# A change to a kernel

A Trainium2 kernel in raw Bass. Each change is traced through the code before it is run; then its result is given, and at the end why.

## The inputs

From the reference program:

~~~python
D_MODEL = 1024
BATCH = 1
SEQ = 2048
DEPTH = 1
D_MIX = D_MODEL
DN_WIDTH = D_MIX // 2
DN_HEADS = 4
DN_HEAD_DIM = DN_WIDTH // DN_HEADS
DN_CONV = 4
DN_CHUNK = 64
CF_WIDTH = D_MIX - DN_WIDTH
CF_KERNEL = 31
IN_COLS = 4 * DN_WIDTH + 2 * DN_HEADS + 2 * CF_WIDTH
N_GROUPS = 8
EXPERTS_PER_GROUP = 8
N_EXPERTS = N_GROUPS * EXPERTS_PER_GROUP
TOP_K = 2
D_EXPERT = D_MODEL // 2
MOE_BLOCK = 128
EPS = 1e-6
N_MOD = 6
kernel_name = "hybrid_deltanet_conformer_hmoe_block"
F32 = jnp.float32
_drawn_inputs = setup_inputs
def setup_inputs(seed: int = 0) -> dict:
    key = jax.random.key(seed)
    ks = jax.random.split(key, 32)
    L, D = DEPTH, D_MODEL
    nrm = lambda k, shape, s: jax.random.normal(k, shape, F32) * s
    gain = lambda k, shape: 1.0 + 0.02 * jax.random.normal(k, shape, F32)
    dt = jnp.exp(jax.random.uniform(ks[7], (L, DN_HEADS), F32) * (math.log(0.1) - math.log(1e-3)) + math.log(1e-3))
    return {
        "x": nrm(ks[0], (BATCH, SEQ, D), 1.0),
        "c": nrm(ks[1], (BATCH, D), 1.0),
        "w_ada": nrm(ks[2], (L, D, N_MOD * D), 0.5 * D ** -0.5),
        "b_ada": nrm(ks[3], (L, N_MOD * D), 0.02),
        "norm_pre_mix": gain(ks[4], (L, D)),
        "norm_post_mix": gain(ks[5], (L, D)),
        "w_in": nrm(ks[6], (L, D, IN_COLS), D ** -0.5),
        "dn_conv_w": nrm(ks[8], (L, DN_CONV, 3 * DN_WIDTH), DN_CONV ** -0.5),
        "dn_a_log": jnp.log(jax.random.uniform(ks[9], (L, DN_HEADS), F32, 1.0, 16.0)),
        "dn_dt_bias": dt + jnp.log(-jnp.expm1(-dt)),
        "dn_norm_w": gain(ks[10], (L, DN_HEAD_DIM)),
        "cf_pw1_b": nrm(ks[11], (L, 2 * CF_WIDTH), 0.02),
        "cf_dw_w": nrm(ks[12], (L, CF_KERNEL, CF_WIDTH), CF_KERNEL ** -0.5),
        "cf_dw_b": nrm(ks[13], (L, CF_WIDTH), 0.02),
        "cf_ln_w": gain(ks[14], (L, CF_WIDTH)),
        "cf_ln_b": nrm(ks[15], (L, CF_WIDTH), 0.02),
        "w_out": nrm(ks[16], (L, D_MIX, D), D_MIX ** -0.5),
        "norm_pre_ffn": gain(ks[17], (L, D)),
        "norm_post_ffn": gain(ks[18], (L, D)),
        "w_router_group": nrm(ks[19], (L, D, N_GROUPS), D ** -0.5),
        "b_router_group": nrm(ks[20], (L, N_GROUPS), 0.01),
        "w_router_expert": nrm(ks[21], (L, D, N_EXPERTS), D ** -0.5),
        "b_router_expert": nrm(ks[22], (L, N_EXPERTS), 0.01),
        "w_gate": nrm(ks[23], (L, N_EXPERTS, D, D_EXPERT), D ** -0.5),
        "w_up": nrm(ks[24], (L, N_EXPERTS, D, D_EXPERT), D ** -0.5),
        "w_down": nrm(ks[25], (L, N_EXPERTS, D_EXPERT, D), D_EXPERT ** -0.5),
    }
def setup_inputs(seed=0):
    import zlib
    import numpy as np
    out = dict(_drawn_inputs(seed))
    spreads = {}
    factors = {'cf_ln_b': 2.693, 'norm_post_ffn': 8.0, 'b_router_expert': 2.887}
    for name, (base, spread) in spreads.items():
        noise = np.random.default_rng([zlib.crc32(name.encode()), seed]).standard_normal(out[name].shape)
        drawn = base * np.exp(spread * noise) if base else spread * noise
        out[name] = __import__('jax').numpy.asarray(drawn.astype(out[name].dtype))
    for name, factor in factors.items():
        out[name] = (out[name] * factor).astype(out[name].dtype)
    return out
~~~

## The kernel

This version passes the check below. Parts that the changes do not touch are left out, as marked.

~~~python
from contextlib import ExitStack
import numpy as np
import concourse.bass as bass
from concourse import mybir
from concourse.alu_op_type import AluOpType as ALU
P = 128
SEQ, D = 2048, 1024
NCH = SEQ // P
KD = D // P
HEADS, HD = 4, 128
DNW = HEADS * HD
CFW = D - DNW
CFG = CFW // P
DNT, CFT = 4, 31
QKVG = 3 * DNW // P
COL_Z, COL_BA, COL_CFA, COL_CFB = 3 * DNW, 4 * DNW, 4 * DNW + 2 * HEADS, 4 * DNW + 2 * HEADS + CFW
IN_COLS = COL_CFB + CFW
LEVELS = 7
# ... lines 19 to 21 left out
DE = 512
KE = DE // P
# ... lines 24 to 38 left out
CH_DWB = CH_CFW + CFG * CFT
CH_LNW, CH_LNB = CH_DWB + CFG, CH_DWB + 2 * CFG
CH_COLS = CH_DWB + 3 * CFG
C_ID, C_UI, C_US, C_LS, C_ONE, C_LV = 0, 1, 2, 3, 4, 5
# ... lines 43 to 51 left out
def build_setup(nc, ctx, t, dram):
    with ExitStack() as own:
# ... lines 54 to 86 left out
        def _(act):
# ... lines 88 to 99 left out
            act.dma_start(t.wout[:], dram["w_out"]).then_inc(w_in_loaded, 16)
# ... lines 101 to 124 left out
        def _(dve):
# ... lines 126 to 141 left out
            dve.tensor_copy(t.B1[:], cols[:, 0, :])
# ... lines 143 to 150 left out
def build_mixer(nc, t, dram):
    sems = []
    with ExitStack() as own:
# ... lines 154 to 158 left out
        xin = sb("xin", [P, D])
        junk = sb("junk", [P, D], BF16)
        hT = sb("hT", [P, KD, P])
        pre = sb("pre", [P, QKVG, DNT - 1 + P])
        cfpre = sb("cfpre", [P, CFG, CFT - 1 + P])
        cv = sb("cv", [P, QKVG, P])
        cvf = sb("cvf", [P, CFG, P])
        glut = sb("glut", [P, CFG, P])
        zg = sb("zg", [P, HEADS, HD])
# ... lines 168 to 174 stand in the diff
        kw, bv = sb("kw", [P, HEADS, HD]), sb("bv", [P, HEADS, HD])
        EU, KT, attnT = sb("EU", [P, HEADS, P]), sb("KT", [P, HEADS, P]), sb("attnT", [P, HEADS, P])
        Kl = [sb("Kl0", [P, HEADS, P]), sb("Kl1", [P, HEADS, P])]
# ... lines 178 to 180 left out
        lnsq = sq[:, 0:CFG, :]
        lnr = sb("lnr", [P, P])
        (ss0, rs0, ss1, rs1, ss2, rs2, v0, v1, v2) = (small[:, n:n + 1] for n in range(9))
# ... lines 184 to 196 left out
        pj = [ps("pj0_ps", [P, 4, P]), ps("pj1_ps", [P, 4, P])]
        misc = ps("misc_ps", [P, 512])
        b5, b6, b7 = (ps(f"dn{n}_ps", [P, HEADS, P]) for n in range(3))
        wideT = wide[:].rearrange("p (k c) -> p k c", k=KD)
        m_ssq, m_gate, m_ba = misc[:, 0:8], misc[:, 8:20], misc[:, 24:32]
        m_mean, m_var, m_lg = misc[:, 128:256], misc[:, 256:384], misc[:, 384:384 + NR]
        (x_loaded, x_ss, x_var, x_rstd, xn_ready, xnT_ps, hT_ready) = map(sem, (
            "x_loaded", "x_ss", "x_var", "x_rstd", "xn_ready", "xnT_ps", "hT_ready"))
        (cfa_ps, cfb_ps, q_ps, k_ps, v_ps, z_ps, ba_ps) = map(sem, (
            "cfa_ps", "cfb_ps", "q_ps", "k_ps", "v_ps", "z_ps", "ba_ps"))
        (cfa_evac, cfb_evac, q_evac, k_evac, v_evac, z_evac) = map(sem, (
# ... lines 208 to 210 left out
        (ba_biased, ba_neg, ba_exp, ba_ln, beta_den, softplus, g_ready, gU_ready, dec_ps, gates_ps,
         dec_exp, gates_exp, EU_ready, nbe_ready) = map(sem, (
            "ba_biased", "ba_neg", "ba_exp", "ba_ln", "beta_den", "softplus", "g_ready", "gU_ready",
            "dec_ps", "gates_ps", "dec_exp", "gates_exp", "EU_ready", "nbe_ready"))
        (qkv_act, qk_sq, kv_ps, ssq_ps, ssn_ready, rqk_ready, khat_ready, bv_ready, kw_ready, kdec_ready,
         khatT_ps, khatT_ready, kk_ps, attn_ps, KT_ready, attnT_ready) = map(sem, (
# ... lines 217 to 221 left out
        (wT_ps, nwT_ready, oS_ps, vn_ps, vn_ready, oa_ps, dS_ps, S_decayed, S_ready, o_step, o_ss, o_rs,
         o_gated, oT_ps, oT_ready) = map(sem, (
            "wT_ps", "nwT_ready", "oS_ps", "vn_ps", "vn_ready", "oa_ps", "dS_ps", "S_decayed", "S_ready",
            "o_step", "o_ss", "o_rs", "o_gated", "oT_ps", "oT_ready"))
        (mean_ps, xc_ready, xc_sq, var_ps, lnr_var, lnr_ready, cfn_ready, cf_ready) = map(sem, (
            "mean_ps", "xc_ready", "xc_sq", "var_ps", "lnr_var", "lnr_ready", "cfn_ready", "cf_ready"))
        (xr_loaded, mix_ps, mix_ss, mix_var, mix_rstd, mix_normed, x1_ready, x1_ss, x1_var, x1_rstd,
         h2n_ready, x1_out, h2n_out, h2T_ps, h2T_ready, lg_ps, lg_ready, lg_out, pstep, consts_set) = map(sem, (
            "xr_loaded", "mix_ps", "mix_ss", "mix_var", "mix_rstd", "mix_normed", "x1_ready", "x1_ss",
            "x1_var", "x1_rstd", "h2n_ready", "x1_out", "h2n_out", "h2T_ps", "h2T_ready", "lg_ps",
            "lg_ready", "lg_out", "pool_step", "consts_set"))
        ident = t.cst[:, C_ID, :]
        xd = dram["x"].rearrange("(n p) d -> n p d", p=P)
        x1d = dram["x1"].rearrange("(n p) d -> n p d", p=P)
        h2d = dram["h2"].rearrange("(n p) d -> n p d", p=P)
        def chunk(ap, i):
            return ap[bass.ds(i, 1)].rearrange("o p d -> (o p) d")
        ITEMS = ((COL_CFA, 1, cfa_ps, v_evac, 0), (COL_CFB, 0, cfb_ps, z_evac, 0),
                 (0, 1, q_ps, cfa_evac, 1), (DNW, 0, k_ps, cfb_evac, 1), (2 * DNW, 1, v_ps, q_evac, 1))
        block = own.enter_context(nc.Block())
        @block.sync
        def _(sp):
            def load_x(j):
                sp.wait_ge(xnT_ps, j)
                sp.dma_start(xin[:], chunk(xd, j)).then_inc(x_loaded, 16)
            def load_xr(i):
                sp.wait_ge(x1_out, 16 * i)
                sp.wait_ge(x1_rstd, i)
                sp.wait_ge(h2n_ready, i)
                sp.dma_start(x1[:], chunk(xd, i)).then_inc(xr_loaded, 16)
            def stores(i):
# ... lines 253 to 255 left out
                sp.dma_start(chunk(h2d, i), h2n[:]).then_inc(h2n_out, 16)
                sp.wait_ge(lg_ready, i + 1)
                sp.dma_start(chunk(dram["lg"], i), lgs[:]).then_inc(lg_out, 16)
# ... lines 259 to 266 stand in the diff
                stores(i)
            sp.wait_ge(x1_out, 16 * NCH)
            sp.wait_ge(h2n_out, 16 * NCH)
            sp.wait_ge(lg_out, 16 * NCH)
        @block.tensor
# ... lines 272 to 280 stand in the diff
                    col, bank, written, reader, same = ITEMS[g // 4]
                    if g == 0:
                        pe.wait_ge(hT_ready, j + 1)
                    if g % 4 == 0:
                        pe.wait_ge(reader, j + same)
                    for k in range(KD):
                        mm = pe.matmul(pj[bank][:, g % 4, :], t.win[:, k, col + (g % 4) * P:col + (g % 4 + 1) * P],
                                       hT[:, k, :], start=(k == 0), stop=(k == KD - 1))
                    if g % 4 == 3:
                        mm.then_inc(written, 1)
            def project_z(j):
                pe.wait_ge(k_evac, j + 1)
                for k in range(KD):
                    mm = pe.matmul(pj[0][:].rearrange("p a b -> p (a b)"), hT[:, k, :], t.win[:, k, COL_Z:COL_Z + DNW],
# ... lines 295 to 300 stand in the diff
                mm.then_inc(ba_ps, 1)
            def decays(j):
                pe.wait_ge(gU_ready, j + 1)
                pe.wait_ge(oT_ready, j)
                pe.matmul(b7[:], t.cst[:, C_LS, :], gU[:], start=True, stop=True).then_inc(dec_ps, 1)
                pe.matmul(m_gate[:, 0:4], t.cst[:, C_UI, :], g4, start=True, stop=True)
                pe.matmul(m_gate[:, 4:8], t.cst[:, C_LS, :], g4, start=True, stop=True)
                pe.matmul(m_gate[:, 8:12], t.cst[:, C_ONE, :], g4, start=True, stop=True).then_inc(gates_ps, 1)
            def keys(i):
# ... lines 310 to 312 left out
                for h in range(HEADS):
                    pe.transpose(b5[:, h, :], qkvT[:, HEADS + h, :], ident)
                for h in range(HEADS):
# ... lines 316 to 322 stand in the diff
            def ln_mean(i):
                pe.wait_ge(cf_tap, CFT * (i + 1))
                pe.wait_ge(ssn_ready, i + 1)
                for g in range(CFG):
                    mm = pe.matmul(m_mean, t.cst[:, C_ONE, :], cvf[:, g, :], start=(g == 0), stop=(g == CFG - 1))
                mm.then_inc(mean_ps, 1)
            def ln_var(i):
                pe.wait_ge(xc_sq, i + 1)
                for g in range(CFG):
                    mm = pe.matmul(m_var, t.cst[:, C_ONE, :], lnsq[:, g, :], start=(g == 0), stop=(g == CFG - 1))
                mm.then_inc(var_ps, 1)
            def scores(i):
# ... lines 335 to 343 left out
            def level_p(i, l):
                pe.wait_ge(mask_done, i * LEVELS + l + 1)
                if l > 0:
                    pe.wait_ge(t_ready, i * (LEVELS - 1) + l)
# ... lines 348 to 352 left out
            def level_tn(i, l):
                pe.wait_ge(p_ready, i * LEVELS + l + 1)
                if l == 0:
                    pe.wait_ge(attnT_ready, i + 1)
                else:
                    pe.wait_ge(n_ready, i * LEVELS + l)
# ... lines 359 to 362 left out
                for h in range(HEADS):
                    mm = pe.matmul(b7[:, h, :], Pm[:, h, :], ident if l == 0 else N[:, h, :], start=True, stop=True)
                mm.then_inc(pn_ps, 1)
            def scan(i, j):
                pe.wait_ge(n_ready, LEVELS * (i + 1))
                pe.wait_ge(kw_ready, i + 1)
                for h in range(HEADS):
                    mm = pe.matmul(b5[:, h, :], kw[:, h, :], N[:, h, :], start=True, stop=True)
# ... lines 371 to 381 left out
                for h in range(HEADS):
                    mm = pe.matmul(b6[:, h, :], khat[:, h, :], vn[:, h, :], start=True, stop=True)
                mm.then_inc(dS_ps, 1)
                for h in range(HEADS):
                    mm = pe.matmul(b5[:, h, :], attnT[:, h, :], vn[:, h, :], start=True, stop=True)
                mm.then_inc(oa_ps, 1)
            def head_transposes(i):
                pe.wait_ge(o_gated, i + 1)
# ... lines 390 to 460 stand in the diff
                act.wait_ge(x_loaded, 16 * (j + 1))
                act.wait_ge(x_rstd, j)
                act.activation(junk[:], xin[:], ACT.Square, accum_out=ss0).then_inc(x_ss, 1)
            def front_hT(j):
# ... lines 465 to 479 stand in the diff
                    ins = act.activation(glut[:, g, :], pj[0][:, g, :], ACT.Tanh,
                                         bias=t.halfb[:, CFG + g:CFG + g + 1], scale=0.5)
                ins.then_inc(cfb_evac, 1)
            def front_qkv(j, n, written, evac):
                act.wait_ge(written, j + 1)
                if n == 0:
                    act.wait_ge(halo_dn, j + 1)
                bank = pj[1 - n % 2]
                act.copy(pre[:, 4 * n:4 * n + 4, DNT - 1:], bank[:]).then_inc(evac, 1)
            def front_z(j):
                act.wait_ge(z_ps, j + 1)
                act.wait_ge(o_gated, j)
                act.activation(zg[:], pj[0][:], ACT.Silu).then_inc(z_evac, 1)
            def front_gates(j):
                act.wait_ge(ba_neg, j + 1)
                act.wait_ge(beta_den, j)
                act.activation(e8, en, ACT.Exp).then_inc(ba_exp, 1)
                act.wait_ge(ba_exp, j + 1)
                act.activation(l4, e8[:, 4:8], ACT.Ln, bias=1.0).then_inc(ba_ln, 1)
            def front_decays(j):
                act.wait_ge(dec_ps, j + 1)
                act.wait_ge(attnT_ready, j)
                act.activation(EU[:], b7[:], ACT.Exp).then_inc(dec_exp, 1)
                act.wait_ge(gates_ps, j + 1)
                act.wait_ge(S_decayed, j)
                act.wait_ge(o_step, 2 * j)
                act.activation(ex, m_gate, ACT.Exp).then_inc(gates_exp, 1)
            def qkv(i):
                act.wait_ge(dn_tap, 12 * (i + 1))
# ... lines 509 to 516 stand in the diff
                act.copy(khatT[:], b5[:]).then_inc(khatT_ready, 1)
            def ln_square(i):
                act.wait_ge(xc_ready, i + 1)
                act.wait_ge(ssq_ps, i + 1)
                act.activation(lnsq, xc[:], ACT.Square).then_inc(xc_sq, 1)
            def ln_act(i):
                act.wait_ge(cfn_ready, i + 1)
                act.wait_ge(lg_ps, i)
                for g in range(CFG):
                    ins = act.activation(mixT[:, HEADS + g, :], xc[:, g, :], ACT.Silu,
                                         bias=t.chp[:, CH_LNB + g:CH_LNB + g + 1],
                                         scale=t.chp[:, CH_LNW + g:CH_LNW + g + 1])
                ins.then_inc(cf_ready, 1)
            def scan(i):
                act.wait_ge(wT_ps, i + 1)
                act.copy(nwT[:], b5[:]).then_inc(nwT_ready, 1)
                act.wait_ge(vn_ps, i + 1)
                act.copy(vn[:], b6[:]).then_inc(vn_ready, 1)
# ... lines 535 to 543 stand in the diff
                act.wait_ge(h2T_ps, i + 1)
                for k in range(KD):
# ... lines 546 to 588 stand in the diff
                pool.wait_ge(after, j + 1)
                pool.tensor_tensor(mid, src, eps_d, ALU.add).then_inc(var, 1)
                pool.wait_ge(var, j + 1)
                pool.tensor_tensor(dst, mid, hp[:, 0:1], ALU.pow).then_inc(done, 1)
            def front_rstd(j):
                pool.wait_ge(xn_ready, j)
                rsqrt_row(ss0, v0, rs0, x_ss, x_var, x_rstd, j)
            def front_z(j):
                pool.wait_ge(z_evac, j + 1)
                pool.tensor_tensor(zg[:], zg[:], over_heads(t.dnn[:], HEADS), ALU.mult).then_inc(z_ready, 1)
            def front_gU(j):
                pool.wait_ge(g_ready, j + 1)
                pool.wait_ge(p1_ps, LEVELS * j)
                pool.tensor_tensor(gU[:], over_heads(t.cst[:, C_UI, :], HEADS), over_cols(g4, P),
                                   ALU.mult).then_inc(gU_ready, 1)
            def front_EU(j):
                pool.wait_ge(dec_exp, j + 1)
                pool.tensor_tensor(EU[:], EU[:], over_heads(t.cst[:, C_UI, :], HEADS), ALU.mult).then_inc(EU_ready, 1)
            def keys(i):
                pool.wait_ge(ssn_ready, i + 1)
                pool.wait_ge(o_rs, i)
                pool.tensor_tensor(rqk, ssn, hp[:, 0:8], ALU.pow).then_inc(rqk_ready, 1)
                pool.wait_ge(khat_ready, i + 1)
                pool.wait_ge(nbe_ready, i + 1)
                pool.tensor_tensor(kw[:], khat[:], over_cols(nbe, P), ALU.mult).then_inc(kw_ready, 1)
            def key_decay(i):
                pool.wait_ge(khatT_ps, i + 1)
                pool.wait_ge(kw_ready, i + 1)
                pool.tensor_tensor(khat[:], khat[:], over_cols(ex[:, 4:8], P), ALU.mult).then_inc(kdec_ready, 1)
            def mask(i, l):
# ... lines 619 to 621 left out
                else:
                    pool.wait_ge(p1_ps, i * LEVELS + max(l - 1, 0))
                pool.tensor_tensor(Kl[l % 2][:], KT[:], over_heads(t.cst[:, C_LV + l, :], HEADS),
                                   ALU.mult).then_inc(mask_done, 1)
            def ln_rstd(i):
                pool.wait_ge(lnr_var, i + 1)
                pool.tensor_tensor(lnr[:], lnr[:], hp[:], ALU.pow).then_inc(lnr_ready, 1)
            def state(i):
                pool.wait_ge(vn_ps, i + 1)
                pool.wait_ge(oS_ps, i + 1)
                pool.tensor_tensor(S[:], S[:], over_cols(ex[:, 8:12], P), ALU.mult).then_inc(S_decayed, 1)
            def head_rstd(i):
# ... lines 634 to 645 left out
            pool.memset(eps_d, D * EPS)
            pool.memset(eps_hd2, HD * HD * EPS)
            pool.memset(S[:], 0.0)
# ... lines 649 to 687 stand in the diff
                dve.wait_ge(x_rstd, j + 1)
# ... lines 689 to 695 stand in the diff
                else:
                    dve.wait_ge(v_evac, j)
                    dve.wait_ge(dn_tap, 12 * j)
                    dve.tensor_copy(pre[:, :, 0:DNT - 1], pre[:, :, P:P + DNT - 1]).then_inc(halo_dn, 1)
                    dve.wait_ge(cf_tap, CFT * j)
                    dve.tensor_copy(cfpre[:, :, 0:CFT - 1], cfpre[:, :, P:P + CFT - 1]).then_inc(halo_cf, 1)
            def front_glu(j):
                dve.wait_ge(cfa_evac, j + 1)
                dve.wait_ge(cfb_evac, j + 1)
                dve.wait_ge(halo_cf, j + 1)
                new = cfpre[:, :, CFT - 1:]
                dve.scalar_tensor_tensor(new, glut[:], 1.0, new, ALU.add, ALU.mult).then_inc(glu_done, 1)
            def cf_rounds(j, first, last):
                for r in range(first, last):
# ... lines 710 to 713 left out
                    else:
                        dve.wait_ge(cf_tap, j * CFT + r)
                    for g in range(CFG):
                        w = t.chp[:, CH_CFW + g * CFT + r:CH_CFW + g * CFT + r + 1]
                        src = cfpre[:, g, r:r + P]
                        if r == 0:
                            ins = dve.tensor_scalar(cvf[:, g, :], src, w, t.chp[:, CH_DWB + g:CH_DWB + g + 1],
                                                    ALU.mult, ALU.add)
                        else:
                            ins = dve.scalar_tensor_tensor(cvf[:, g, :], src, w, cvf[:, g, :], ALU.mult, ALU.add)
                    ins.then_inc(cf_tap, 1)
            def dn_conv(j, n, evac):
# ... lines 726 to 731 stand in the diff
                        dve.wait_ge(dn_tap, j * 12 + n * DNT + r)
                    for g in range(4 * n, 4 * n + 4):
                        w = t.chp[:, CH_DNW + g * DNT + r:CH_DNW + g * DNT + r + 1]
                        src = pre[:, g, r:r + P]
                        if r == 0:
                            ins = dve.tensor_scalar(cv[:, g, :], src, w, None, ALU.mult)
                        else:
                            ins = dve.scalar_tensor_tensor(cv[:, g, :], src, w, cv[:, g, :], ALU.mult, ALU.add)
                    ins.then_inc(dn_tap, 1)
            def front_ba(j):
                dve.wait_ge(ba_ps, j + 1)
                dve.wait_ge(ba_exp, j)
                dve.tensor_tensor(bal, m_ba, t.babias[:], ALU.add).then_inc(ba_biased, 1)
                dve.wait_ge(ba_biased, j + 1)
                dve.tensor_scalar(en[:, 0:4], bal[:, 0:4], -1.0, None, ALU.mult)
                dve.scalar_tensor_tensor(en[:, 4:8], bal[:, 4:8], -1.0, bal[:, 4:8], ALU.mult, ALU.min).then_inc(ba_neg, 1)
            def front_g(j):
# ... lines 749 to 757 left out
            def front_nbe(j):
                dve.wait_ge(gates_exp, j + 1)
                dve.wait_ge(g_ready, j + 1)
                dve.scalar_tensor_tensor(nbe, beta, -1.0, ex[:, 0:4], ALU.mult, ALU.mult).then_inc(nbe_ready, 1)
            def keys(i):
                dve.wait_ge(ssq_ps, i + 1)
                dve.tensor_scalar(ssn, m_ssq, EPS, None, ALU.add).then_inc(ssn_ready, 1)
            def khats(i):
                dve.wait_ge(kv_ps, i + 1)
                dve.wait_ge(g_ready, i + 1)
                dve.tensor_tensor(bv[:], b6[:], over_cols(beta, P), ALU.mult).then_inc(bv_ready, 1)
                dve.wait_ge(rqk_ready, i + 1)
                dve.wait_ge(dS_ps, i)
                dve.tensor_tensor(khat[:], b5[:], over_cols(rqk[:, 4:8], P), ALU.mult).then_inc(khat_ready, 1)
            def ln_center(i):
                dve.wait_ge(mean_ps, i + 1)
                dve.wait_ge(cf_ready, i)
                dve.scalar_tensor_tensor(xc[:], over_heads(m_mean, CFG), -1.0 / CFW, cvf[:], ALU.mult,
                                         ALU.add).then_inc(xc_ready, 1)
            def ln_eps(i):
                dve.wait_ge(var_ps, i + 1)
                dve.wait_ge(cfn_ready, i)
                dve.tensor_scalar(lnr[:], m_var, 1.0 / CFW, EPS, ALU.mult, ALU.add).then_inc(lnr_var, 1)
            def ln_scale(i):
                dve.wait_ge(lnr_ready, i + 1)
                dve.wait_ge(xc_sq, i + 1)
                dve.tensor_tensor(xc[:], xc[:], over_heads(lnr[:], CFG), ALU.mult).then_inc(cfn_ready, 1)
            def scores(i):
# ... lines 786 to 792 left out
            def level_p(i, l):
                dve.wait_ge(p1_ps, i * LEVELS + l + 1)
# ... lines 795 to 797 left out
                else:
                    dve.wait_ge(pn_ps, i * LEVELS + l)
                dve.tensor_tensor(Pm[:], b5[:], over_cols(beta, P), ALU.mult).then_inc(p_ready, 1)
            def level_t(i, l):
                if l < LEVELS - 1:
                    dve.wait_ge(tp_ps, i * (LEVELS - 1) + l + 1)
                    if l == 0:
                        dve.wait_ge(o_ss, i)
                    else:
                        dve.wait_ge(t_ready, i * (LEVELS - 1) + l)
                    dve.tensor_tensor(T[:], over_heads(ident, HEADS) if l == 0 else T[:], b6[:],
                                      ALU.subtract).then_inc(t_ready, 1)
            def level_n(i, l):
                dve.wait_ge(pn_ps, i * LEVELS + l + 1)
                if l == 0:
                    dve.wait_ge(vn_ps, i)
                else:
                    dve.wait_ge(n_ready, i * LEVELS + l)
                dve.tensor_tensor(N[:], over_heads(ident, HEADS) if l == 0 else N[:], b7[:],
                                  ALU.subtract).then_inc(n_ready, 1)
            def output(i):
                dve.wait_ge(oS_ps, i + 1)
                dve.wait_ge(mask_done, (i + 1) * LEVELS)
                dve.wait_ge(gates_exp, i + 1)
# ... lines 822 to 827 left out
                dve.tensor_tensor(o1[:], o1[:], b5[:], ALU.add).then_inc(o_step, 1)
                dve.wait_ge(o_step, 2 * i + 2)
                dve.wait_ge(p1_ps, (i + 1) * LEVELS)
# ... lines 831 to 833 left out
            def gate(i):
                dve.wait_ge(o_rs, i + 1)
                dve.tensor_tensor(o1[:], o1[:], over_cols(orr, P), ALU.mult).then_inc(o_scaled, 1)
                dve.wait_ge(z_ready, i + 1)
                dve.wait_ge(o_scaled, i + 1)
# ... lines 839 to 846 stand in the diff
                dve.tensor_tensor(x1[:], x1[:], h2n[:], ALU.add).then_inc(x1_ready, 1)
            def h2(i):
                dve.wait_ge(x1_rstd, i + 1)
                dve.wait_ge(x1_ready, i + 1)
                dve.tensor_scalar(h2n[:], x1[:], rs2, ROOT_D, ALU.mult, ALU.mult).then_inc(h2n_ready, 1)
            def logits(i):
                dve.wait_ge(lg_ps, i + 1)
# ... lines 854 to 859 stand in the diff
            cf_rounds(0, 0, CFT)
# ... lines 861 to 922 stand in the diff
    with ExitStack() as own:
        def sb(name, shape, dt=F32):
# ... lines 925 to 927 left out
        lg = sb("lg_all", [P, NCH, NR])
        ids0 = sb("ids0", [P, NCH, 2], I32)
        io8 = sb("io8", [P, 2, NG])
        iop = sb("iop", [P, 1])
        gm, gs, m1, m2, ix, ew, dk = (sb(n, [P, NCH]) for n in ("gm", "gs", "m1", "m2", "ix", "ew", "dk"))
        ge, eq, ohg, sel, oh1, oh2, sel2 = (sb(n, [P, NCH, NG]) for n in ("ge", "eq", "ohg", "sel", "oh1", "oh2", "sel2"))
        M1, M2, MM, CC, V = (sb(n, [P, NCH, NG, EPG]) for n in ("M1", "M2", "MM", "CC", "V"))
# ... lines 935 to 937 left out
        di, rowi = sb("di", [P, NCH], I32), sb("rowi", [P, NCH], I32)
        dest = sb("dest", [P, NCH, 2], U32)
# ... lines 940 to 943 left out
        rk = own.enter_context(nc.psum_tensor("rank_ps", [P, NCH * NE], F32))
# ... lines 945 to 953 left out
        def _(sp):
# ... lines 955 to 960 left out
            sp.wait_ge(scattered, 16 * 2 * NCH)
# ... lines 962 to 964 left out
        def _(pool):
# ... lines 966 to 973 left out
            pool.wait_ge(scattered, 16 * 2 * NCH)
# ... lines 975 to 996 left out
        def _(dve):
            count = [0]
            def then(ins):
                count[0] += 1
                ins.then_inc(step, 1)
# ... lines 1002 to 1080 left out
def build_experts(nc, r, t, dram):
    with ExitStack() as own:
# ... lines 1083 to 1091 left out
        hs, hT = two(sb, "hid", [P, DE]), two(sb, "hidT", [P, KE, P])
        y = two(sb, "y", [P, D])
        gcol, scol = two(sb, "gather_rows", [P, 1], U32), two(sb, "scatter_rows", [P, 1], U32)
        gu = [own.enter_context(nc.psum_tensor(f"gu{u}_ps", [P, D], F32)) for u in range(2)]
# ... lines 1096 to 1104 left out
        ident = t.cst[:, C_ID, :]
# ... lines 1106 to 1109 left out
        def _(sp):
            pairs = pairs_of(sp)
            landed = [sp.alloc_register("gate_up_landed"), sp.alloc_register("down_landed")]
            def load(i, u):
# ... lines 1114 to 1117 left out
                first = isinstance(i, int)
# ... lines 1119 to 1174 left out
        def _(pe):
# ... lines 1176 to 1199 left out
            def down(i, u, slot, half):
# ... lines 1201 to 1203 left out
                pe.wait_ge(yh_read, 4 * i + max(2 * u + half - 1, 0) if u or half else 4 * i)
# ... lines 1205 to 1227 left out
        def _(act):
            pairs = pairs_of(act)
            def x_evac(i, u):
                act.wait_ge(xT_ps[u], i + 1)
                act.wait_ge(up_ps[u], i)
                for k in range(KD):
                    ins = act.activation(xT[u][:, k, :], gu[u][:, k * P:(k + 1) * P], ACT.Identity,
                                         bias=t.B2[:, k:k + 1], scale=t.A2[:, k:k + 1])
                ins.then_inc(xT_ready[u], 1)
# ... lines 1237 to 1240 left out
            def hid_evac(i, u):
                act.wait_ge(hidT_ps[u], i + 1)
                act.wait_ge(yh_ps, 4 * i)
                act.copy(hT[u][:], hp[u][:]).then_inc(hidT_ready[u], 1)
# ... lines 1245 to 1254 left out
        def _(dve):
# ... lines 1256 to 1260 left out
            def y_evac(i, u, half):
                dve.wait_ge(yh_ps, 4 * i + 2 * u + half + 1)
                dve.wait_ge(y_out[u], 16 * i)
                dve.tensor_copy(y[u][:, half * 512:(half + 1) * 512], yp[half][:]).then_inc(yh_read, 1)
# ... lines 1265 to 1273 left out
def build_combine(nc, r, t, dram):
    with ExitStack() as own:
# ... lines 1276 to 1287 left out
        y_in, x_in, first, moe, ss_done, var_done, rs_done, scaled, added, stored = (two(sem, n) for n in (
# ... lines 1289 to 1326 left out
        def _(dve):
            dve.wait_ge(g2_in, 16)
            with dve.Fori(0, TURNS) as i:
                for u in range(2):
# ... lines 1331 to 1333 left out
                    dve.tensor_scalar(oo[u][:], yy[u][:, 0, :], w[:, 0:1], None, ALU.mult).then_inc(first[u], 1)
# ... lines 1335 to 1414 left out
~~~

## The check

Each version is built for the chip and then run in the instruction-level simulator with its race detector on. The run must end, and the outputs must be finite and agree with the reference within bounds. A version can fail by a data race, a semaphore race, a deadlock, NaN or inf, wrong values, a read of memory that it has not written, or a refusal by the build. The simulator fills memory that was never written with NaN and refuses most reads of bytes that still belong to an earlier tile.

## Change 1, to the kernel above

~~~diff
--- before.py
+++ after.py
@@ -168,7 +168,7 @@
         small = sb("small", [P, 96])
         qkvT = sb("qkvT", [P, QKVG, P])
         h2n = sb("h2n", [P, D])
-        sq = h2n[:].rearrange("p (g c) -> p g c", g=2 * HEADS)
+        sq = cv[:, 0:2 * HEADS, :]
         x1 = sb("x1", [P, D])
         mixT = sb("mixT", [P, KD, P])
         khat, khatT = sb("khat", [P, HEADS, HD]), sb("khatT", [P, HEADS, P])
@@ -259,8 +259,8 @@
             load_x(0)
             load_x(1)
             with sp.Fori(0, NCH - 2) as i:
+                load_x(i + 2)
                 load_xr(i)
-                load_x(i + 2)
                 stores(i)
             for i in (NCH - 2, NCH - 1):
                 load_xr(i)
@@ -272,9 +272,10 @@
         def _(pe):
             def front_transposes(j):
                 pe.wait_ge(xn_ready, j + 1)
-                pe.wait_ge(hT_ready, j)
+                pe.wait_ge(v_evac, j)
+                pe.wait_ge(z_evac, j)
                 for k in range(KD):
-                    mm = pe.transpose(wideT[:, k, :], xin[:, k * P:(k + 1) * P], ident)
+                    mm = pe.transpose(pj[1 - k // 4][:, k % 4, :], xin[:, k * P:(k + 1) * P], ident)
                 mm.then_inc(xnT_ps, 1)
             def project(j, first, last):
                 for g in range(first, last):
@@ -295,6 +296,8 @@
                                    start=(k == 0), stop=(k == KD - 1))
                 mm.then_inc(z_ps, 1)
                 pe.wait_ge(lnr_var, j)
+                if not isinstance(j, int) or j > 1:
+                    pe.wait_ge(lg_ready, j - 1)
                 for k in range(KD):
                     mm = pe.matmul(m_ba, hT[:, k, :], t.win[:, k, COL_BA:COL_BA + 2 * HEADS],
                                    start=(k == 0), stop=(k == KD - 1))
@@ -316,7 +319,7 @@
                     mm = pe.transpose(b6[:, h, :], qkvT[:, 2 * HEADS + h, :], ident)
                 mm.then_inc(kv_ps, 1)
                 pe.wait_ge(qk_sq, i + 1)
-                pe.wait_ge(lg_ready, i)
+                pe.wait_ge(gates_exp, i + 1)
                 for h in range(2 * HEADS):
                     mm = pe.matmul(m_ssq[:, h:h + 1], sq[:, h, :], t.cst[:, C_ONE, 0:1], start=True, stop=True)
                 mm.then_inc(ssq_ps, 1)
@@ -390,71 +393,80 @@
                 for h in range(HEADS):
                     mm = pe.transpose(b7[:, h, :], o1[:, h, :], ident)
                 mm.then_inc(oT_ps, 1)
-            def project_out(i, fronts):
-                pe.wait_ge(hT_ready, fronts)
-                pe.wait_ge(cf_ready, i + 1)
-                pe.wait_ge(oT_ready, i + 1)
+            def project_out(i, first, last):
+                if first:
+                    pe.wait_ge(cf_ready, i + 1)
+                    pe.wait_ge(h2T_ready, i)
+                else:
+                    pe.wait_ge(oT_ready, i + 1)
                 for half in range(2):
-                    for k in range(KD):
+                    for k in range(first, last):
                         mm = pe.matmul(wide[:, half * 512:(half + 1) * 512], mixT[:, k, :],
-                                       t.wout[:, k, half * 512:(half + 1) * 512], start=(k == 0), stop=(k == KD - 1))
-                mm.then_inc(mix_ps, 1)
-            def router(i, fronts):
+                                       t.wout[:, k, half * 512:(half + 1) * 512], start=(k == HEADS), stop=(k == HEADS - 1))
+                if not first:
+                    mm.then_inc(mix_ps, 1)
+            def router_transposes(i):
                 pe.wait_ge(h2n_ready, i + 1)
                 hv = h2n[:].rearrange("p (q k) -> p k q", k=KD)
                 for k in range(KD):
                     mm = pe.transpose(wideT[:, k, :], hv[:, k, :], ident)
                 mm.then_inc(h2T_ps, 1)
+            def router(i, lns):
                 pe.wait_ge(h2T_ready, i + 1)
-                pe.wait_ge(gates_exp, fronts)
+                pe.wait_ge(lnr_var, lns)
                 for k in range(KD):
                     mm = pe.matmul(m_lg, mixT[:, k, :], t.wr[:, k, :], start=(k == 0), stop=(k == KD - 1))
                 mm.then_inc(lg_ps, 1)
-            pe.wait_ge(consts_set, 1)
-            front_transposes(0)
-            project(0, 0, 20)
-            project_z(0)
-            decays(0)
-            with pe.Fori(0, NCH - 1) as i:
+            def turn(i, before, front, ahead):
                 j = i + 1
                 keys(i)
-                pe.wait_ge(h2T_ready, i)
-                front_transposes(j)
+                if front:
+                    project(j, 0, 4)
                 pe.wait_ge(khat_ready, i + 1)
                 for h in range(HEADS):
                     mm = pe.transpose(b5[:, h, :], khat[:, h, :], ident)
                 mm.then_inc(khatT_ps, 1)
                 ln_mean(i)
-                project(j, 0, 4)
+                if front:
+                    project(j, 4, 5)
                 scores(i)
+                if before:
+                    router_transposes(i - 1)
+                if front:
+                    project(j, 5, 7)
                 ln_var(i)
                 for l in range(LEVELS):
                     level_p(i, l)
-                    project(j, 4 + (16 * (2 * l)) // 14, 4 + (16 * (2 * l + 1)) // 14)
+                    if front:
+                        project(j, 7 + (13 * 2 * l) // 14, 7 + (13 * (2 * l + 1)) // 14)
                     level_tn(i, l)
-                    project(j, 4 + (16 * (2 * l + 1)) // 14, 4 + (16 * (2 * l + 2)) // 14)
+                    if front:
+                        project(j, 7 + (13 * (2 * l + 1)) // 14, 7 + (13 * (2 * l + 2)) // 14)
+                    if before and l == 0:
+                        router(i - 1, i + 1)
                 scan(i, j)
-                project_z(j)
+                if front:
+                    project_z(j)
+                if ahead:
+                    front_transposes(i + 2)
+                project_out(i, HEADS, KD)
                 head_transposes(i)
-                project_out(i, j + 1)
-                decays(j)
-                router(i, j + 1)
-            i = NCH - 1
-            keys(i)
-            pe.wait_ge(khat_ready, i + 1)
-            for h in range(HEADS):
-                mm = pe.transpose(b5[:, h, :], khat[:, h, :], ident)
-            mm.then_inc(khatT_ps, 1)
-            ln_mean(i)
-            scores(i)
-            ln_var(i)
-            for l in range(LEVELS):
-                level_p(i, l)
-                level_tn(i, l)
-            scan(i, i)
-            head_transposes(i)
-            project_out(i, NCH)
-            router(i, NCH)
+                project_out(i, 0, HEADS)
+                if front:
+                    decays(j)
+            pe.wait_ge(consts_set, 1)
+            front_transposes(0)
+            project(0, 0, 20)
+            project_z(0)
+            front_transposes(1)
+            decays(0)
+            turn(0, False, True, True)
+            with pe.Fori(1, NCH - 2) as i:
+                turn(i, True, True, True)
+            turn(NCH - 2, True, True, False)
+            turn(NCH - 1, True, False, False)
+            router_transposes(NCH - 1)
+            router(NCH - 1, NCH)
         @block.scalar
         def _(act):
             def front_ss(j):
@@ -465,15 +477,16 @@
                 act.wait_ge(xnT_ps, j + 1)
                 act.wait_ge(ba_ps, j)
                 for k in range(KD):
-                    ins = act.activation(hT[:, k, :], wideT[:, k, :], ACT.Identity, bias=t.B1[:, k:k + 1],
+                    ins = act.activation(hT[:, k, :], pj[1 - k // 4][:, k % 4, :], ACT.Identity, bias=t.B1[:, k:k + 1],
                                          scale=t.A1[:, k:k + 1])
                 ins.then_inc(hT_ready, 1)
-            def front_glu(j):
+            def front_glu_a(j):
                 act.wait_ge(cfa_ps, j + 1)
                 act.wait_ge(halo_cf, j + 1)
                 for g in range(CFG):
                     ins = act.activation(cfpre[:, g, CFT - 1:], pj[1][:, g, :], ACT.Identity, bias=t.halfb[:, g:g + 1], scale=0.5)
                 ins.then_inc(cfa_evac, 1)
+            def front_glu_b(j):
                 act.wait_ge(cfb_ps, j + 1)
                 act.wait_ge(glu_done, j)
                 for g in range(CFG):
@@ -509,8 +522,6 @@
                 act.wait_ge(oS_ps, i)
                 act.activation(qkvT[:], cv[:], ACT.Silu).then_inc(qkv_act, 1)
                 act.wait_ge(qkv_act, i + 1)
-                act.wait_ge(h2n_out, 16 * i)
-                act.wait_ge(h2T_ps, i)
                 act.activation(sq[:], qkvT[:, 0:2 * HEADS, :], ACT.Square).then_inc(qk_sq, 1)
             def khat_evac(i):
                 act.wait_ge(khatT_ps, i + 1)
@@ -535,9 +546,10 @@
             def heads(i):
                 act.wait_ge(oT_ps, i + 1)
                 act.copy(mixT[:, 0:HEADS, :], b7[:]).then_inc(oT_ready, 1)
-            def post(i):
+            def mix_squares(i):
                 act.wait_ge(mix_ps, i + 1)
                 act.activation(junk[:], wide[:], ACT.Square, accum_out=ss1).then_inc(mix_ss, 1)
+            def x1_squares(i):
                 act.wait_ge(x1_ready, i + 1)
                 act.activation(junk[:], x1[:], ACT.Square, accum_out=ss2).then_inc(x1_ss, 1)
             def h2(i):
@@ -546,43 +558,59 @@
                     ins = act.activation(mixT[:, k, :], wideT[:, k, :], ACT.Identity, bias=t.B2[:, k:k + 1],
                                          scale=t.A2[:, k:k + 1])
                 ins.then_inc(h2T_ready, 1)
+            def turn(i, before, front, ahead):
+                j = i + 1
+                if before:
+                    mix_squares(i - 1)
+                    x1_squares(i - 1)
+                khat_evac(i)
+                ln_square(i)
+                if front:
+                    front_glu_a(j)
+                if before:
+                    h2(i - 1)
+                if front:
+                    front_glu_b(j)
+                ln_act(i)
+                if front:
+                    front_qkv(j, 0, q_ps, q_evac)
+                if ahead:
+                    front_ss(i + 2)
+                if front:
+                    front_qkv(j, 1, k_ps, k_evac)
+                    front_qkv(j, 2, v_ps, v_evac)
+                scan(i)
+                if front:
+                    front_z(j)
+                if ahead:
+                    front_hT(i + 2)
+                if front:
+                    front_gates(j)
+                heads(i)
+                if front:
+                    front_decays(j)
+                    qkv(j)
             front_ss(0)
             front_hT(0)
-            front_glu(0)
+            front_glu_a(0)
+            front_glu_b(0)
             front_qkv(0, 0, q_ps, q_evac)
             front_qkv(0, 1, k_ps, k_evac)
             front_qkv(0, 2, v_ps, v_evac)
             front_z(0)
+            front_ss(1)
+            front_hT(1)
             front_gates(0)
             front_decays(0)
-            with act.Fori(0, NCH - 1) as i:
-                j = i + 1
-                qkv(i)
-                front_ss(j)
-                front_hT(j)
-                khat_evac(i)
-                ln_square(i)
-                front_glu(j)
-                ln_act(i)
-                front_qkv(j, 0, q_ps, q_evac)
-                front_qkv(j, 1, k_ps, k_evac)
-                front_qkv(j, 2, v_ps, v_evac)
-                scan(i)
-                front_z(j)
-                heads(i)
-                front_gates(j)
-                post(i)
-                front_decays(j)
-                h2(i)
-            i = NCH - 1
-            qkv(i)
-            khat_evac(i)
-            ln_square(i)
-            ln_act(i)
-            scan(i)
-            heads(i)
-            post(i)
-            h2(i)
+            qkv(0)
+            turn(0, False, True, True)
+            with act.Fori(1, NCH - 2) as i:
+                turn(i, True, True, True)
+            turn(NCH - 2, True, True, False)
+            turn(NCH - 1, True, False, False)
+            mix_squares(NCH - 1)
+            x1_squares(NCH - 1)
+            h2(NCH - 1)
         @block.gpsimd
         def _(pool):
             def rsqrt_row(src, mid, dst, after, var, done, j):
@@ -649,39 +677,39 @@
             pool.memset(pre[:, :, 0:DNT - 1], 0.0)
             pool.memset(cfpre[:, :, 0:CFT - 1], 0.0).then_inc(consts_set, 1)
             pool.wait_ge(consts_set, 1)
-            front_rstd(0)
-            front_z(0)
-            front_gU(0)
-            front_EU(0)
-            with pool.Fori(0, NCH - 1) as i:
+            def turn(i, before, front, ahead):
                 j = i + 1
-                front_rstd(j)
+                if before:
+                    rsqrt_row(ss1, v1, rs1, mix_ss, mix_var, mix_rstd, i - 1)
                 keys(i)
+                if before:
+                    rsqrt_row(ss2, v2, rs2, x1_ss, x1_var, x1_rstd, i - 1)
                 key_decay(i)
                 mask(i, 0)
                 mask(i, 1)
                 ln_rstd(i)
                 for l in range(2, LEVELS):
                     mask(i, l)
+                if ahead:
+                    front_rstd(i + 2)
                 state(i)
                 head_rstd(i)
-                front_z(j)
-                front_gU(j)
-                rsqrt_row(ss1, v1, rs1, mix_ss, mix_var, mix_rstd, i)
-                rsqrt_row(ss2, v2, rs2, x1_ss, x1_var, x1_rstd, i)
-                front_EU(j)
-            i = NCH - 1
-            keys(i)
-            key_decay(i)
-            mask(i, 0)
-            mask(i, 1)
-            ln_rstd(i)
-            for l in range(2, LEVELS):
-                mask(i, l)
-            state(i)
-            head_rstd(i)
-            rsqrt_row(ss1, v1, rs1, mix_ss, mix_var, mix_rstd, i)
-            rsqrt_row(ss2, v2, rs2, x1_ss, x1_var, x1_rstd, i)
+                if front:
+                    front_z(j)
+                    front_gU(j)
+                    front_EU(j)
+            front_rstd(0)
+            front_z(0)
+            front_rstd(1)
+            front_gU(0)
+            front_EU(0)
+            turn(0, False, True, True)
+            with pool.Fori(1, NCH - 2) as i:
+                turn(i, True, True, True)
+            turn(NCH - 2, True, True, False)
+            turn(NCH - 1, True, False, False)
+            rsqrt_row(ss1, v1, rs1, mix_ss, mix_var, mix_rstd, NCH - 1)
+            rsqrt_row(ss2, v2, rs2, x1_ss, x1_var, x1_rstd, NCH - 1)
         @block.vector
         def _(dve):
             def front_xn(j):
@@ -689,7 +717,7 @@
                 dve.wait_ge(x_ss, j + 1)
                 dve.tensor_scalar(xin[:], xin[:], rs0, ROOT_D, ALU.mult, ALU.mult).then_inc(xn_ready, 1)
             def front_halo(j):
-                if isinstance(j, int):
+                if isinstance(j, int) and j == 0:
                     dve.wait_ge(consts_set, 1)
                     dve.engine_nop().then_inc(halo_dn, 1)
                     dve.engine_nop().then_inc(halo_cf, 1)
@@ -726,6 +754,8 @@
                 dve.wait_ge(evac, j + 1)
                 if n == 0:
                     dve.wait_ge(qkv_act, j)
+                    dve.wait_ge(ssq_ps, j)
+                    dve.wait_ge(var_ps, j)
                     dve.wait_ge(halo_dn, j + 1)
                 for r in range(DNT):
                     if r > 0:
@@ -839,8 +869,8 @@
                 dve.tensor_tensor(o1[:], o1[:], zg[:], ALU.mult).then_inc(o_gated, 1)
             def post(i):
                 dve.wait_ge(mix_rstd, i + 1)
-                dve.wait_ge(xc_sq, i + 1)
-                dve.wait_ge(var_ps, i + 1)
+                dve.wait_ge(h2n_out, 16 * i)
+                dve.wait_ge(h2T_ps, i)
                 dve.scalar_tensor_tensor(h2n[:], wide[:], rs1, t.G1[:], ALU.mult, ALU.mult).then_inc(mix_normed, 1)
                 dve.wait_ge(mix_normed, i + 1)
                 dve.wait_ge(xr_loaded, 16 * (i + 1))
@@ -854,6 +884,48 @@
                 dve.wait_ge(lg_out, 16 * i)
                 dve.tensor_tensor(lgs[:], m_lg, t.rbias[:], ALU.add).then_inc(lg_ready, 1)
             o2_ready, o_scaled = sem("o2_ready"), sem("o_scaled")
+            def turn(i, before, front, ahead):
+                j = i + 1
+                keys(i)
+                if front:
+                    front_halo(j)
+                if before:
+                    post(i - 1)
+                khats(i)
+                ln_center(i)
+                if before:
+                    h2(i - 1)
+                scores(i)
+                ln_eps(i)
+                for l in range(LEVELS):
+                    r = 4 * (l - 1)
+                    level_p(i, l)
+                    if front and l > 0:
+                        cf_rounds(j, r, r + 2)
+                    level_t(i, l)
+                    level_n(i, l)
+                    if l == 0:
+                        ln_scale(i)
+                        if before:
+                            logits(i - 1)
+                        if front:
+                            front_glu(j)
+                    elif front:
+                        cf_rounds(j, r + 2, r + 4)
+                if ahead:
+                    front_xn(i + 2)
+                output(i)
+                if front:
+                    cf_rounds(j, 24, 27)
+                gate(i)
+                if front:
+                    front_ba(j)
+                    front_g(j)
+                    dn_conv(j, 0, q_evac)
+                    dn_conv(j, 1, k_evac)
+                    dn_conv(j, 2, v_evac)
+                    cf_rounds(j, 27, CFT)
+                    front_nbe(j)
             front_xn(0)
             front_halo(0)
             front_glu(0)
@@ -861,62 +933,18 @@
             dn_conv(0, 0, q_evac)
             dn_conv(0, 1, k_evac)
             dn_conv(0, 2, v_evac)
+            front_xn(1)
             front_ba(0)
             front_g(0)
             front_nbe(0)
-            with dve.Fori(0, NCH - 1) as i:
-                j = i + 1
-                keys(i)
-                front_xn(j)
-                khats(i)
-                ln_center(i)
-                front_halo(j)
-                scores(i)
-                ln_eps(i)
-                level_p(i, 0)
-                level_t(i, 0)
-                level_n(i, 0)
-                ln_scale(i)
-                level_p(i, 1)
-                level_t(i, 1)
-                level_n(i, 1)
-                front_glu(j)
-                for l in range(2, LEVELS):
-                    r = 6 * (l - 2)
-                    level_p(i, l)
-                    cf_rounds(j, r, r + 3)
-                    level_t(i, l)
-                    level_n(i, l)
-                    cf_rounds(j, r + 3, r + 6)
-                output(i)
-                cf_rounds(j, 30, CFT)
-                gate(i)
-                dn_conv(j, 0, q_evac)
-                dn_conv(j, 1, k_evac)
-                front_ba(j)
-                front_g(j)
-                post(i)
-                h2(i)
-                front_nbe(j)
-                dn_conv(j, 2, v_evac)
-                logits(i)
-            i = NCH - 1
-            keys(i)
-            khats(i)
-            ln_center(i)
-            scores(i)
-            ln_eps(i)
-            for l in range(LEVELS):
-                level_p(i, l)
-                level_t(i, l)
-                level_n(i, l)
-                if l == 0:
-                    ln_scale(i)
-            output(i)
-            gate(i)
-            post(i)
-            h2(i)
-            logits(i)
+            turn(0, False, True, True)
+            with dve.Fori(1, NCH - 2) as i:
+                turn(i, True, True, True)
+            turn(NCH - 2, True, True, False)
+            turn(NCH - 1, True, False, False)
+            post(NCH - 1)
+            h2(NCH - 1)
+            logits(NCH - 1)
     nc.clear_and_free_semaphores(sems)
     nc.all_engine_barrier()
 def build_routing(nc, r, t, dram):
~~~

### Trace

1. Hunks in order.
- `sq` moves from `h2n` to `cv[:, 0:8, :]`, so `lnsq` is now `cv[:, 0:4, :]`.
- SP: `load_x(i + 2)` goes before `load_xr(i)`.
- PE `front_transposes` writes `pj[1]` (k 0..3) and `pj[0]` (k 4..7); it waits `v_evac` and `z_evac` in place of `hT_ready`.
- `project_z` gains a `lg_ready, j - 1` wait; `keys` swaps `lg_ready, i` for `gates_exp, i + 1`.
- `project_out` is split into k 4..7 and then 0..3; the router is split and delayed one turn; every engine but SP gets `turn()`.
- Act: `front_hT` reads `pj`, the GLU is split, and `qkv` loses its h2n waits.
- Pool: reordered.
- DVE: `front_halo` tests `j == 0`, `dn_conv` adds `ssq_ps` and `var_ps`, and `post` swaps its waits.

2. `sq` in `cv`. `act.activation(qkvT[:], cv[:], ...)` reads cv, then `act.wait_ge(qkv_act, i + 1)` precedes the write of cv[0:8]. The PE reads it in `m_ssq` (`ssq_ps`). `ln_square` overwrites cv[0:4] only after `ssq_ps, i + 1`; `ln_var` reads that (`var_ps`). Can DVE `dn_conv(j, 0)` overwrite too soon? With j = i+1 it waits `qkv_act, j`, `ssq_ps, j` and `var_ps, j`, all of them chunk i. Convs n=1 and n=2 follow on DVE behind the same waits. For j = 0 the counts are 0. `cv` is created before `sq`. Closed.

3. `h2n` is now used only by post, h2, the store and the router transposes. `post(i)` waits `h2n_out, 16 * i` (store i-1 landed) and `h2T_ps, i` (transposes of i-1 have read it). The dropped `xc_sq` and `var_ps` waits guarded lnsq, which has left. Closed.

4. `pj` banks. Before `front_transposes(i+2)` the last users are v in pj[1] and z in pj[0] for chunk i+1. `v_evac, i+2` and `z_evac, i+2` say both were read. The following `project(j, 0, ..)` waits `hT_ready, j + 1`, so Act's reads of both banks are over before cfa or cfb writes. `hT` itself is rewritten after `ba_ps, j`: for j = i+2 that is `project_z(i+1)`, the last reader. Prologue: `front_transposes(1)` needs v_evac 1 and z_evac 1, and `front_hT(1)` needs ba_ps 1. These agree.

5. `xin`. `load_x(i+2)` waits xnT_ps i+2, meaning transposes(i+1), which PE issues in turn i-1 (prologue for i=0). Loads reach 15 at i=13; `ahead` is true for turns 0..13, so `front_ss` covers 2..15. Counts match.

6. `wide`. `project_out(i, 4, 8)` waits `h2T_ready, i`: Act has read the transposes of i-1, and those came after `h2n_ready`, hence after `post(i-1)` and `mix_squares(i-1)`. Does the split sum survive? `start=(k == HEADS)` opens each half at k=4; the halves are 512 fp32, one bank each. The Trainium skill's PSUM page says a starting matmul clears bits only in its own bank, and between the parts PE writes only b7, so k 0..3 accumulate. `mm.then_inc(mix_ps, 1)` comes only after the second part. `router_transposes(i-1)` in turn i follows `h2n_ready, i`, so wide has been read by Act and DVE.

7. `mixT`. `h2(i-1)` writes all eight groups after h2T_ps i, which PE issued after `project_out(i-1)`. `ln_act(i)` waits `lg_ps, i`, so router(i-1) has read them; `heads(i)` comes later on Act and writes 0..3, and PE's first part of `project_out(i)` reads 4..7. Disjoint.

8. The `misc` bank has many readers, so a collision is the question. Take turn i.
- keys writes m_ssq after gates_exp i+1 (Act has read m_gate). `front_ba(i)` was read before gU, and so before the gates. logits(i-2) was read before `project_z(i)`, by `lg_ready, j - 1`.
- ln_mean waits ssn_ready; ln_var waits xc_sq, behind xc_ready, so m_mean is read.
- `router(i-1, i+1)` waits lnr_var i+1, so m_var is read.
- project_z(i+1) writes m_ba after lg_ready i = logits(i-1). At i=1, j=2, the value is 1. At turn 0, j=1 skips it, and no logits exist. At i=14, j=15, the value is 14.
- decays waits gU_ready, behind m_ba's read.
- Turn 15 has no project_z; `router(15, 16)` waits h2T_ready 16, behind post(15), which follows logits(14) on DVE.

No overlap is found.

9. Deadlock, middle turn i=5. Act `mix_squares(4)` needs mix_ps 5 (turn 4). Pool rsqrt follows, then DVE `post(4)` with xr_loaded 80. SP reaches load_xr(4) after load_x(6), which needs xnT_ps 6 from turn 3. `x1_squares(4)`; pool `keys(5)` needs khat_ready, which DVE gives after post(4); then the rsqrt for rs2. DVE `ln_center(5)` needs mean_ps: PE project(6,0,4) needs hT_ready 7 from turn 4. Then `h2(4)`, and PE transposes after scores. Does PE's scores wait on Act's `khat_evac`? It follows x1_squares, already free.

10. Same turn, levels. project takes g 7 after level_tn(0): 7+26//14 = 8, so cfb_ps is raised before `router`. Act h2(4) precedes front_glu_b. DVE `level_n(0)`, `ln_scale`, logits (lg_ps 5), then front_glu (cfb_evac 7). router needs ln_eps, which DVE issued before level_p(0). q ends with g=11 at l=2 and v with g=19 at l=6. Act `front_ss(7)` needs load_x(7), behind stores(4), which needs lg_ready 5 from l=0. Fine.

11. Tail of the turn. PE front_transposes(7) needs xn_ready 8 (DVE before `output`; pool's front_rstd(7) before `state`) and z_evac 7: Act front_z(6) needs o_gated 6 from gate(5), which needs PE only through scan. front_hT(7) follows. front_gates(6) needs front_ba(6) after gate; then heads(5), and decays(6) after oT_ready 6. DVE front_nbe waits gates_exp 7, which Act issues before qkv(6). No cycle.

12. Halo: j=1 in turn 0 and j=15 in turn 14 are Python integers; `and j == 0` sends both to the copying branch. Waits at j=1: v_evac 1, dn_tap 12, cf_tap 31. Conv rounds per turn: 0..24 in l 1..6, then 24..27 and 27..31; all 31 are made once. Act writes cfpre after halo_cf j+1.

13. Small tiles. rs1 is rewritten after mix_ss i, whose PE writes waited on h2T_ready, behind post's earlier read. rs2 follows x1_ss, behind x1_ready, later on DVE than the previous h2. rs0 waits xn_ready. `junk` is Act's alone, with chained waits between uses. Final x1 loads wait x1_rstd and h2n_ready.

14. Left out: the waits at the heads of `keys`, `scores` and `mask`, and the r == 0 wait of `cf_rounds`. The b5/b6/b7 order on PE is unchanged, and o_gated before head_transposes covers DVE's reads of b5.

15. No fault was met. The riskiest access is the lnsq/sq overlay in `cv`, closed by `dve.wait_ge(var_ps, j)` with `ssq_ps, j`; the next is the misc bank, closed by `pe.wait_ge(lg_ready, j - 1)`. What remains is risk in unseen lines. The forecast is a pass.

Verdict before the run: it passes the check (chance of passing: 84 in 100).

### Result

The version passed the check.

## Why change 1 passed

A near version deadlocked:

~~~text
DeadlockException: Deadlock detected!
simulate(): machine quiescent with 47 timeline(s) still parked — deadlock:
  core 0 I-2179: parked on SemWait { wait: SyncWait { sync_type: semaphore, id: 135, ant_name: Some("halo_cf"), wait_mode: sem_ge_imm, wait_value: Some(1), wait_reg: None }, receive_overhead_ns: 8 }
  core 0 I-2527: parked on SemWait { wait: SyncWait { sync_type: semaphore, id: 115, ant_name: Some("x_ss"), wait_mode: sem_ge_imm, wait_value: Some(2), wait_reg: None }, receive_overhead_ns: 35 }
[cut]
~~~

From that version to this one:

~~~diff
--- before.py
+++ after.py
@@ -260,6 +260,6 @@
             load_x(1)
             with sp.Fori(0, NCH - 2) as i:
+                load_x(i + 2)
                 load_xr(i)
-                load_x(i + 2)
                 stores(i)
             for i in (NCH - 2, NCH - 1):
@@ -575,4 +575,7 @@
                 if front:
                     front_qkv(j, 0, q_ps, q_evac)
+                if ahead:
+                    front_ss(i + 2)
+                if front:
                     front_qkv(j, 1, k_ps, k_evac)
                     front_qkv(j, 2, v_ps, v_evac)
@@ -581,5 +584,4 @@
                     front_z(j)
                 if ahead:
-                    front_ss(i + 2)
                     front_hT(i + 2)
                 if front:
@@ -689,8 +691,8 @@
                 for l in range(2, LEVELS):
                     mask(i, l)
+                if ahead:
+                    front_rstd(i + 2)
                 state(i)
                 head_rstd(i)
-                if ahead:
-                    front_rstd(i + 2)
                 if front:
                     front_z(j)
@@ -698,6 +700,6 @@
                     front_EU(j)
             front_rstd(0)
+            front_z(0)
             front_rstd(1)
-            front_z(0)
             front_gU(0)
             front_EU(0)
@@ -911,7 +913,7 @@
                     elif front:
                         cf_rounds(j, r + 2, r + 4)
-                output(i)
                 if ahead:
                     front_xn(i + 2)
+                output(i)
                 if front:
                     cf_rounds(j, 24, 27)
@@ -926,5 +928,4 @@
                     front_nbe(j)
             front_xn(0)
-            front_xn(1)
             front_halo(0)
             front_glu(0)
@@ -933,4 +934,5 @@
             dn_conv(0, 1, k_evac)
             dn_conv(0, 2, v_evac)
+            front_xn(1)
             front_ba(0)
             front_g(0)
~~~

A fragile place is the prologue, where chunk 1's front now starts before turn 0. DVE's `front_xn(1)` waits `x_rstd` 2. Pool's `front_rstd(1)` supplies that after `x_ss` 2, and Act's `front_ss(1)` supplies `x_ss` 2. On Act, `front_ss(1)` stands behind `front_glu_a(0)`, which waits `halo_cf` 1, and only DVE's `front_halo(0)` gives that.

The near version put `front_xn(1)` directly after `front_xn(0)`, ahead of `front_halo(0)`, so DVE held back the increment that Act needed and the ring closed. Its message shows both ends: I-2179 parked on `halo_cf` at 1, likely Act's `front_glu_a(0)`, and I-2527 on `x_ss` at 2, likely Pool's `front_rstd(1)`. The message names no engine.

This version issues `front_xn(1)` after `dn_conv(0, 2, v_evac)`, so the halo, GLU and convolutions of chunk 0 run first. Act then passes `front_z(0)` and reaches `front_ss(1)`.

The deciding rule is queue order: a wait holds back everything later on its in-order queue. In the turns, `pe.wait_ge(lg_ready, j - 1)` guards the misc bank and `dve.wait_ge(var_ps, j)` guards `cv`.

On a chip. No chip run of this version is shown, and a pass in the simulator leaves that open.

The trace in hindsight. The forecast was right. Steps 2, 4, 6 and 8 settled the memory reuse, and steps 9 to 11 the middle turn. Apart from the j = 0 counts in step 2 and a mention in step 5, the prologue was traced only in step 4, for v_evac 1, z_evac 1 and ba_ps 1. DVE's `front_xn(1)` was never set against `front_halo(0)` and Act's `front_ss(1)`, which is where the near version hung, so the central risk was met without being checked. Step 14 left unseen waits open; the pass settles them for this run.

To carry over. When a software pipeline is made one stage deeper, trace the prologue engine by engine as well as a middle turn. Check that no early wait for the next chunk stands ahead of an increment that the engines which are to meet that wait still need first.
